# A change to a kernel

A Trainium2 kernel in Tile. Each change is traced through the code before it is run; then its result is given, and at the end why.

## The inputs

From the reference program:

~~~python
D_MODEL = 1024
BATCH = 1
SEQ = 1024
DEPTH = 1
GRID_W = 64
CTX_LEN = 256
N_MOD = 6
MLSTM_HEADS = 4
MLSTM_DQK = 128
MLSTM_DV = 256
MLSTM_CHUNK = 64
CONV_K = 5
DIFF_HEADS = 8
DIFF_HEAD_DIM = 64
Q_BLOCK = 128
ROPE_BASE = 10000.0
ROPE_AXIS_DIM = DIFF_HEAD_DIM // 2
ROPE_FREQS = ROPE_AXIS_DIM // 2
FFN_HIDDEN = -(-8 * D_MODEL // (3 * 256)) * 256
M_QK_W = MLSTM_HEADS * MLSTM_DQK
M_V_W = MLSTM_HEADS * MLSTM_DV
M_GATES = 4 * MLSTM_HEADS
DA_W = DIFF_HEADS * 2 * DIFF_HEAD_DIM
IN_SIZES = (M_QK_W, M_QK_W, M_V_W, M_V_W, M_GATES, DA_W, DA_W, DA_W, D_MODEL, D_MODEL)
IN_WIDTH = sum(IN_SIZES)
IN_SPLIT_POINTS = tuple(int(s) for s in np.cumsum(IN_SIZES)[:-1])
kernel_name = 'hybrid_mlstm_diffattn_dit_block'
_drawn_inputs = setup_inputs
def setup_inputs(seed: int = 0) -> dict:
    key = jax.random.key(seed)
    ks = jax.random.split(key, 32)
    def nrm(k, shape, s):
        return jax.random.normal(k, shape, jnp.float32) * s
    fg_base = jnp.linspace(3.0, 6.0, MLSTM_HEADS, dtype=jnp.float32)[None, :]
    b_gate = jnp.concatenate([
        nrm(ks[9], (DEPTH, MLSTM_HEADS), 0.1),
        fg_base + nrm(ks[10], (DEPTH, MLSTM_HEADS), 0.1),
        nrm(ks[11], (DEPTH, MLSTM_HEADS), 0.1),
        fg_base + nrm(ks[12], (DEPTH, MLSTM_HEADS), 0.1)], axis=-1)
    return {
        'x': nrm(ks[0], (BATCH, SEQ, D_MODEL), 1.0),
        'c': nrm(ks[1], (BATCH, D_MODEL), 1.0),
        'ctx': nrm(ks[2], (BATCH, CTX_LEN, D_MODEL), 1.0),
        'c_ctx': nrm(ks[3], (D_MODEL,), 1.0),
        'w_mod': nrm(ks[4], (DEPTH, D_MODEL, N_MOD * D_MODEL), D_MODEL ** -0.5),
        'b_mod': nrm(ks[5], (DEPTH, N_MOD * D_MODEL), 0.02),
        'norm1': 1.0 + nrm(ks[6], (DEPTH, D_MODEL), 0.02),
        'norm2': 1.0 + nrm(ks[7], (DEPTH, D_MODEL), 0.02),
        'w_in': nrm(ks[8], (DEPTH, D_MODEL, IN_WIDTH), D_MODEL ** -0.5),
        'b_gate': b_gate,
        'conv_w': nrm(ks[13], (DEPTH, CONV_K, 2 * M_QK_W), CONV_K ** -0.5),
        'conv_b': nrm(ks[14], (DEPTH, 2 * M_QK_W), 0.02),
        'mlstm_norm': 1.0 + nrm(ks[15], (DEPTH, M_V_W), 0.02),
        'q_norm': 1.0 + nrm(ks[16], (DEPTH, DIFF_HEAD_DIM), 0.02),
        'k_norm': 1.0 + nrm(ks[17], (DEPTH, DIFF_HEAD_DIM), 0.02),
        'lam_vecs': nrm(ks[18], (DEPTH, 4, DIFF_HEAD_DIM), 0.1),
        'diff_norm': 1.0 + nrm(ks[19], (DEPTH, 2 * DIFF_HEAD_DIM), 0.02),
        'w_branch_a': nrm(ks[20], (DEPTH, M_V_W, D_MODEL), M_V_W ** -0.5),
        'w_branch_b': nrm(ks[21], (DEPTH, DA_W, D_MODEL), DA_W ** -0.5),
        'w_out': nrm(ks[22], (DEPTH, D_MODEL, D_MODEL), D_MODEL ** -0.5),
        'w_ffn_in': nrm(ks[23], (DEPTH, D_MODEL, 2 * FFN_HIDDEN), D_MODEL ** -0.5),
        'w_ffn_out': nrm(ks[24], (DEPTH, FFN_HIDDEN, D_MODEL), FFN_HIDDEN ** -0.5),
    }
def setup_inputs(seed=0):
    import zlib
    import numpy as np
    out = dict(_drawn_inputs(seed))
    spreads = {}
    factors = {'norm1': 8.0,
     'norm2': 11.518,
     'conv_b': 200.0,
     'mlstm_norm': 94.022,
     'q_norm': 8.0,
     'k_norm': 8.0,
     'diff_norm': 80.003}
    for name, (base, spread) in spreads.items():
        noise = np.random.default_rng([zlib.crc32(name.encode()), seed]).standard_normal(out[name].shape)
        drawn = base * np.exp(spread * noise) if base else spread * noise
        out[name] = jnp.asarray(drawn.astype(out[name].dtype))
    for name, factor in factors.items():
        out[name] = (out[name] * factor).astype(out[name].dtype)
    return out
~~~

## The kernel

This version passes the check below. Parts that the changes do not touch are left out, as marked.

~~~python
import heapq
import math
from contextlib import ExitStack
import numpy as np
import concourse.bass as bass
import concourse.tile as tile
from concourse import mybir
F32 = mybir.dt.float32
F32R = mybir.dt.float32r
AF = mybir.ActivationFunctionType
ALU = mybir.AluOpType
AX = mybir.AxisListType
PSUM = bass.MemoryType.PSUM
DRAM = bass.MemoryType.DRAM
P = 128
D = 1024
S = 1024
CT = 256
KK = D // P
NT = S // P
NCT = CT // P
TOK = S + CT
NCH = TOK // P
MH = 4
# ... lines 25 to 29 left out
KEYS = TOK
# ... lines 31 to 45 left out
LB = 1
# ... lines 47 to 56 left out
KO = 1
KB = 1
# ... lines 59 to 66 left out
class Engine:
    def __init__(self, rec, name):
        self._rec, self._name = rec, name
    def __getattr__(self, func):
        return lambda *args, **kw: self._rec.add(self._name, func, args, kw)
class Recorder:
# ... lines 73 to 80 left out
    def clear(self):
        self.ops, self.preds, self.hist = [], [], {}
        self.in_order = 0
    @staticmethod
    def runs(off, dims):
        dims = [(s, c) for s, c in dims if c > 1 and s != 0]
        lo = off + sum(min(0, s * (c - 1)) for s, c in dims)
        hi = off + sum(max(0, s * (c - 1)) for s, c in dims) + 1
        n = 1
        while dims and dims[-1][0] == n:
            n *= dims.pop()[1]
        starts = [off]
        for s, c in dims:
            if s < 0 or len(starts) * c > 32:
                return lo, hi, ((lo, hi),)
            starts = [x + s * k for x in starts for k in range(c)]
        return lo, hi, tuple((x, x + n) for x in starts)
    @staticmethod
    def region(ap):
        dims = ap.ap
        if ap.space == DRAM:
            lo = ap.offset + sum(min(0, s * (n - 1)) for s, n in dims)
            hi = ap.offset + sum(max(0, s * (n - 1)) for s, n in dims) + 1
            return 0, 1, lo, hi, ((lo, hi),)
# ... lines 105 to 114 stand in the diff
        if "out" in kw:
            outs.append(kw["out"])
        else:
            outs.append(aps.pop(0))
        if "accum_out" in kw:
# ... lines 120 to 126 stand in the diff
                h = self.hist.setdefault(ap.name, [])
                keep = []
                shared = ap.space == PSUM
                for e in h:
                    if e[0] < p1 and p0 < e[1] and e[2] < f1 and f0 < e[3] and (
                            (len(runs) == 1 and len(e[6]) == 1)
                            or any(a < d and c < b for a, b in runs for c, d in e[6])):
                        other = shared and (e[5] == i or self.ops[e[5]][0] != eng)
                        if (wr or e[4] or other) and e[5] != i:
                            preds.add(e[5])
                        if wr and p0 <= e[0] and e[1] <= p1 and f0 <= e[2] and e[3] <= f1 and (
                                len(runs) == 1 or runs == e[6]):
                            continue
                    keep.append(e)
                keep.append((p0, p1, f0, f1, wr, i, runs))
# ... lines 142 to 147 stand in the diff
        for s, c in outs[0].ap[1:]:
            n *= c
        n_in = 1
        for s, c in ins[0].ap[1:] if ins else ():
            n_in *= c
        if eng == "tensor":
            if func == "transpose":
                return 0.109
            if ins[0].dtype == F32R and ins[0].shape[0] < P:
                return n / 4800 + 0.003
            if ins[0].dtype == F32R:
                return n / 2400 * (1 if n >= 256 else 4) + 0.003
            if outs[0].shape[0] < P:
                return n / 1200
            return max(n / 600 + 0.005, 0.22)
        if eng == "vector":
# ... lines 164 to 167 left out
            fast = len(wide) <= 1 and all(a.space != PSUM for a in ins + outs) and func != "reduce_max" and func != "reduce_sum"
            return 0.07 + (0.00052 if fast else 0.00104) * n + 0.06 * sum(a.size() == P for a in ins[1:])
        if eng == "scalar":
            return (0.05 if ins[0].space == PSUM else 0.094) + 0.00083 * n + (0.09 if "accum_out" in kw else 0.0) + 0.1 * sum(a.size() == P for a in ins[1:])
        if eng == "gpsimd":
            if func == "dma_start":
                return 1.08
            if func == "tensor_tensor":
                return (0.147 + (0.00211 if n < 1024 else 0.00167) * n) if kw["op"] != ALU.pow else 0.3 + 0.165 * n
            return 0.163 + 0.00083 * n + 0.08 * sum(a.size() == P for a in ins[1:])
        return outs[0].nbytes() / 360e3
    def order(self):
        ops, preds = self.ops, self.preds
        n = len(ops)
        succ = [[] for _ in range(n)]
        left = [len(p) for p in preds]
        for i, p in enumerate(preds):
# ... lines 185 to 190 left out
        taken = set()
# ... lines 192 to 197 left out
        while len(out) < n:
            best = None
            for e in free:
# ... lines 201 to 220 left out
                if best is None or t < best[0]:
                    best = (t, e, i, bool(av))
            t, e, i, from_av = best
            if turn and e == "sync":
                taken.add(turn.pop())
# ... lines 226 to 245 left out
        return [i for _, i in out]
    def flush(self):
        for i in self.order():
            eng, func, args, kw = self.ops[i][:4]
            getattr(getattr(self.nc, eng), func)(*args, **kw)
        self.clear()
class Slots:
    def __init__(self, pool, bufs, psum):
        self.pool, self.bufs, self.psum = pool, bufs, psum
        self.tags = {}
    def tile(self, shape, dtype, name, tag=None, bufs=None, size=0):
        tag = tag or name
        n = 1
        for d in shape[1:]:
            n *= d
        if tag not in self.tags:
            size = -(-n // 512) * 512 if self.psum else -(-max(n, size) // LINE) * LINE
            self.tags[tag] = [[self.pool.tile([P, size], dtype, name=f"{name}{i}", tag=f"{tag}_{i}", bufs=1)
                               for i in range(bufs or self.bufs)], 0, shape[0], n]
        t = self.tags[tag]
        buf = t[0][t[1] % len(t[0])]
        t[1] += 1
        v = buf[0:shape[0], 0:n]
        if len(shape) == 2:
            return v
        names = "abcd"[:len(shape) - 1]
        return v.rearrange("p (" + " ".join(names) + ") -> p " + " ".join(names),
                           **{x: d for x, d in zip(names[1:], shape[2:])})
class Net:
    def __init__(self, tc, a):
        self.tc, self.nc, self.a = tc, Recorder(tc.nc), a
        self.split_on = "gpsimd"
    def pool(self, st, name, bufs=1, space=None, side=None):
        kw = dict(name=name, bufs=1, side=side)
        if space != DRAM:
            kw["reuse_waits"] = "tile"
        if space is not None:
            kw["space"] = space
        p = st.enter_context(self.tc.tile_pool(**kw))
# ... lines 285 to 288 left out
    def split_w(self, pools, key, src, width, group=""):
# ... lines 290 to 298 left out
        hi = wp.tile([P, width], F32R, name="wh", tag=f"wh{group}{width}")
        lo = wp.tile([P, width], F32R, name="wl", tag=f"wl{group}{width}")
        if self.split_on == "scalar":
            nc.scalar.copy(hi, r)
        else:
            nc.gpsimd.tensor_scalar(out=hi, in0=r, scalar1=1.0, scalar2=1.0, op0=ALU.mult, op1=ALU.mult)
        nc.vector.tensor_tensor(out=lo, in0=r, in1=hi.bitcast(F32), op=ALU.subtract)
        return hi, lo
    def line_up(self, st):
        st.enter_context(self.tc.tile_pool(name="pad", bufs=1, side="right")).tile([P, LINE // 2], F32, name="pad")
    def constants(self, st):
        nc, a = self.nc, self.a
        c = self.cst = self.pool(st, "cst")
        self.ident = c.tile([P, P], F32, name="ident")
        nc.sync.dma_start(self.ident, a["k_ident"])
        self.sel = c.tile([P, 2], F32, name="sel")
        nc.sync.dma_start(self.sel, a["k_sel"])
        self.one = c.tile([P, 1], F32, name="one")
# ... lines 317 to 328 left out
    def mod_tile(self, wp, ps, t, bufs=4):
        nc = self.nc
        R = ps.tile([P, 512], F32, name="modR", tag="modR")
        for i in range(4):
            w = wp.tile([P, 2, 512], F32, name="wm", tag="wm", bufs=bufs)
            nc.sync.dma_start(w, self.a["w_mod"][t][:, 2 * i:2 * i + 2, :])
            for k in range(2):
                kk = 2 * i + k
                g = kk % 4
                nc.tensor.matmul(R[32 * g:32 * g + 32, :], self.cpad[:, kk, :], w[:, k, :],
                                 start=(kk < 4), stop=(kk >= 4), skip_group_check=True)
        rs = wp.tile([P, 512], F32, name="modRs", tag="modRs")
        nc.scalar.copy(rs, R)
# ... lines 342 to 349 left out
    def rstd_of(self, pool, ssq, n, count, scale=1.0):
# ... lines 351 to 356 left out
    def phase_norm1(self, wpools):
        nc, a = self.nc, self.a
        with ExitStack() as st:
# ... lines 360 to 364 left out
            self.X = ps.tile([P, 512], F32, name="X", bufs=1)
# ... lines 366 to 369 left out
            def unit(x, t0=0):
                ssq = p.tile([P, 1], F32, name="ssq", tag="ssq")
                nc.scalar.activation(self.XL[:, KK - 2:KK, t0 * P:t0 * P + 512], x.rearrange("p (a b) -> p a b", a=2),
                                     AF.Square, accum_out=ssq)
# ... lines 374 to 376 left out
            def turned(xs, kk):
                pt = ps.tile([P, len(xs) * P], F32, name="pt", tag="pt")
                for t, x in enumerate(xs):
                    nc.tensor.transpose(pt[:, t * P:(t + 1) * P], x[:, kk * P:(kk + 1) * P], self.ident)
# ... lines 381 to 390 left out
            for kk in range(KK):
                nc.scalar.copy(ct[:, kk, :], turned(cr, kk))
            def modulate(half):
                hs = slice(4 * half, 4 * half + 4)
# ... lines 395 to 398 left out
                for kk in range(4 * half, 4 * half + 4):
                    t, hi = ct[:, kk, :], self.CH[:, kk, :]
                    nc.scalar.activation(hi, t, AF.Identity, scale=self.gn[:, kk, 1:2], bias=self.mod[:, kk, 1:2])
                    nc.vector.tensor_scalar(out=t, in0=t, scalar1=self.gn[:, kk, 1:2],
                                            scalar2=self.mod[:, kk, 1:2], op0=ALU.mult, op1=ALU.add)
                    nc.gpsimd.tensor_tensor(out=self.CL[:, kk, :], in0=t, in1=hi.bitcast(F32), op=ALU.subtract)
            for i, m in enumerate((0, 2, 1, 3)):
# ... lines 406 to 418 left out
            for t0 in (0, 4):
# ... lines 420 to 422 left out
                for kk in range(KK):
                    pt = turned(xs, kk)
                    hi = self.XH[:, kk, sl]
# ... lines 426 to 430 left out
            for h in range(AH):
# ... lines 432 to 434 left out
                hd = dict(w=dw[h], B=p.tile([P, 2, CT], F32R, name="Bc", tag="Bc"),
                          V=p.tile([P, NCT, 2 * P], F32R, name="Vc", tag="Vc"))
                fin = [self.attn_proj(ps, p, hd, t, ctx=True) for t in range(NCT)]
# ... lines 438 to 456 left out
    def gates(self, wpools, ps, rows_out, p, qk, wk):
        nc, a, tc = self.nc, self.a, self.tc
        AT, ET = self.AT, self.ET
        wh, wl = self.w_first[0]
# ... lines 461 to 477 left out
        nc.scalar.activation(t1, t1, AF.Exp, scale=-1.0)
        nc.scalar.activation(t1, t1, AF.Ln, bias=1.0)
# ... lines 480 to 519 left out
        nc.scalar.activation(pr[:, 1, :], pr[:, 1, :], AF.Exp)
        t1v = t1.rearrange("p (c s) -> p c s", c=NCH)
        nc.vector.tensor_tensor(out=t1v, in0=av, in1=ML.unsqueeze(2).to_broadcast([R, NCH, P]), op=ALU.subtract)
        nc.scalar.activation(W1[R:P, :], t1, AF.Exp)
        em = bf
        nc.vector.tensor_tensor(out=em, in0=bf, in1=Mf, op=ALU.add)
        nc.scalar.activation(em, em, AF.Exp, scale=-1.0)
# ... lines 527 to 531 left out
        for c in range(NCH):
            pt = ps.tile([P, P], F32, name="gpt", tag="tr")
            nc.tensor.transpose(pt, W1[:, c * P:(c + 1) * P], self.ident)
            nc.vector.tensor_copy(AT[:, c, :, :], pt.rearrange("p (g r) -> p g r", g=4)[:, :, 0:4])
            pt2 = ps.tile([P, R], F32, name="gpt2", tag="tr")
            nc.tensor.transpose(pt2, em[:, c * P:(c + 1) * P], self.ident[0:R, 0:R])
            nc.vector.tensor_copy(ET[:, c, :, :], pt2.rearrange("p (g r) -> p g r", g=2)[:, :, 0:4])
    def qk_conv(self, wpools, ps, work, h, which, out):
        nc, a = self.nc, self.a
        ci = which * MH + h
        wh, wl = self.split_w(wpools, "qk", a["w_qk"][h, which], 1024, "o" if ci == MH and KO else "")
        whv, wlv = wh.rearrange("p (k m) -> p k m", k=KK), wl.rearrange("p (k m) -> p k m", k=KK)
        wpair = [(whv[:, kk, :], wlv[:, kk, :]) for kk in range(KK)]
        for T, ctx, dest in out:
            pre = work.tile([P, T + 4], F32, name="pre", tag="pre")
            nc.vector.memset(pre[:, 0:2], 0.0)
            nc.vector.memset(pre[:, T + 2:T + 4], 0.0)
            for t0 in range(0, T, 512):
                n = min(512, T)
                pj = ps.tile([P, n], F32, name="pj", tag="pj")
                self.mm3(pj, wpair, self.xpairs(t0, n, ctx))
                nc.scalar.copy(pre[:, 2 + t0:2 + t0 + n], pj)
            acc = dest
            cw = self.convw
            nc.vector.tensor_scalar(out=acc, in0=pre[:, 0:T], scalar1=cw[:, ci, 0:1], scalar2=cw[:, ci, 5:6],
                                    op0=ALU.mult, op1=ALU.add)
            for k in range(1, CONV):
                nc.vector.scalar_tensor_tensor(out=acc, in0=pre[:, k:k + T], scalar=cw[:, ci, k:k + 1], in1=acc,
                                               op0=ALU.mult, op1=ALU.add)
            nc.scalar.activation(pre[:, 0:T], dest, AF.Tanh)
            nc.vector.scalar_tensor_tensor(out=dest, in0=pre[:, 0:T], scalar=1.0, in1=dest, op0=ALU.add, op1=ALU.mult)
    def phase_mlstm(self, wpools, hA_d):
        nc, a = self.nc, self.a
        with ExitStack() as st:
            c = self.pool(st, "mc", side="right")
            self.AT = c.tile([P, NCH, 4, 4], F32, name="AT")
            self.ET = c.tile([P, NCH, 2, 4], F32, name="ET")
            self.PR = c.tile([P, 8, 2 * NCH], F32, name="PR")
# ... lines 570 to 575 left out
            rows = {"M": dr.tile([8, TOK], F32, name="Md"), "pr": dr.tile([8, 2 * NCH], F32, name="prd")}
# ... lines 577 to 591 left out
            for h in range(MH):
                v = self.mlstm_values(wpools, ps, j, slots, h) if h == 0 else None
                qT = qk.tile([P, S], F32, name="qT", tag="qT")
                kT = qk.tile([P, TOK], F32, name="kT", tag="kT")
                self.qk_conv(wpools, ps, wk, h, 1, [(CT, True, kT[:, 0:CT]), (S, False, kT[:, CT:TOK])])
                self.qk_conv(wpools, ps, wk, h, 0, [(S, False, qT)])
# ... lines 598 to 603 left out
            for _ in range(NG1):
                next(self.gates_left)
            nc.rank = 0.0
    def proj256(self, wpools, src, group=""):
        out = []
        for half in range(2):
            wh, wl = self.split_w(wpools, "v", src[half], 1024, group)
            whv, wlv = wh.rearrange("p (k m) -> p k m", k=4), wl.rearrange("p (k m) -> p k m", k=4)
            out += [(whv[:, kk, :], wlv[:, kk, :]) for kk in range(4)]
        return out
    def mlstm_values(self, wpools, ps, j, slots, h):
        nc, a = self.nc, self.a
        wv = self.proj256(wpools, a["w_v"][h]) if h else self.w_first[1]
        v = [None] * NCH
        order = [0, 1, 2, 9, 3, 8, 4, 7, 5, 6]
        for n in order:
# ... lines 620 to 623 left out
            vh, vl = v[n] = slots.pop(0)
            eng, r = nc.vector, pj
            if h == 0:
                eng, r = nc.gpsimd, j.tile([P, DV], F32, name="vr", tag="so", bufs=OB)
                nc.scalar.copy(r, pj)
            nc.scalar.copy(vh[:, 0:DV], pj)
            eng.tensor_tensor(out=vl[:, 0:DV], in0=r, in1=vh[:, 0:DV].bitcast(F32), op=ALU.subtract)
        slots += [v[n] for n in (0, 1, 5, 6, 4, 7, 3, 8, 2, 9)]
        return v
    def mlstm_head(self, wpools, ps, wk, v, j, h, qT, kT, rows, maskd, hA_d):
# ... lines 634 to 640 left out
        seq = [[0, 1] + list(range(2, NCH)), [1, 0] + list(range(NCH - 1, 1, -1))]
        C = [None, None]
        done = set()
        for s in range(NCH):
            for d in range(2):
                n = seq[d][s]
                r = d * 4 + h
                tok = slice(n * P, (n + 1) * P)
                if n >= NCT:
                    t = n - NCT
                    jt = slice(t * P, (t + 1) * P)
# ... lines 652 to 654 left out
                    nc.vector.scalar_tensor_tensor(out=z, in0=Mb, scalar=self.AT[:, n, d, h:h + 1], in1=maskd[:, d, :],
                                                   op0=ALU.subtract, op1=ALU.max)
                    nc.scalar.activation(z, z, AF.Exp, scale=-1.0)
                    nc.scalar.activation(Mb, Mb, AF.Exp, scale=-1.0, bias=self.PR[:, r, n:n + 1])
                    nc.vector.scalar_tensor_tensor(out=Mb, in0=Mb, scalar=sc, in1=qT[:, jt], op0=ALU.mult, op1=ALU.mult)
                    qi = self.parts(j, Mb, f"qi{d}")
                    if n not in done:
                        pS = ps.tile([P, P], F32, name="pS", tag="S", bufs=1)
                        nc.tensor.matmul(pS, kT[:, tok], qT[:, jt], start=True, stop=True)
                        nc.scalar.activation(sq[:, t, :], pS, AF.Copy, scale=sc)
# ... lines 665 to 672 left out
                    if n not in done:
                        done.add(n)
                        nc.scalar.activation(hs[:, t, :], pn[:, 0:DV], AF.Copy, scale=den)
# ... lines 676 to 679 left out
                if s < NCH - 1:
                    pk = ps.tile([P, P], F32, name="pk", tag="tr")
                    nc.tensor.transpose(pk, kT[:, tok], self.ident)
                    kw = [j.tile([P, P], F32R, name="kw", tag=f"kw{x}{d}", bufs=KB) for x in "hl"]
                    wk_n = self.AT[:, n, 2 + d, h:h + 1]
                    nc.scalar.activation(kw[0], pk, AF.Copy, scale=wk_n)
                    nc.vector.scalar_tensor_tensor(out=kw[1], in0=pk, scalar=wk_n, in1=kw[0].bitcast(F32),
                                                   op0=ALU.mult, op1=ALU.subtract)
                    pC = ps.tile([P, DV + 2], F32, name="pC", tag="pC", bufs=1)
                    self.mm3(pC, [kw], [v[n]])
                    if C[d] is None:
                        Cn = j.tile([P, DV + 2], F32, name="Cn", tag=f"C{d}", bufs=1)
                        nc.vector.tensor_copy(Cn, pC)
                    else:
                        Cn = C[d][0]
                        nc.vector.scalar_tensor_tensor(out=Cn, in0=Cn, scalar=self.PR[:, r, NCH + n:NCH + n + 1],
                                                       in1=pC, op0=ALU.mult, op1=ALU.add)
                    C[d] = Cn, None
                    if seq[d][s + 1] >= NCT:
                        Cp = [j.tile([P, DV + 2], F32R, name="Cp", tag=f"C{x}{d}", bufs=1) for x in "hl"]
                        nc.scalar.copy(Cp[0], Cn)
                        nc.gpsimd.tensor_tensor(out=Cp[1], in0=Cn, in1=Cp[0].bitcast(F32), op=ALU.subtract)
                        C[d] = Cn, Cp
    def parts(self, j, x, tag):
        nc = self.nc
        hi = j.tile([P, P], F32R, name="hi", tag=tag + "h", bufs=HB2)
        lo = j.tile([P, P], F32R, name="lo", tag=tag + "l", bufs=LB)
        nc.scalar.copy(hi, x)
        nc.gpsimd.tensor_tensor(out=lo, in0=x, in1=hi.bitcast(F32), op=ALU.subtract)
        return hi, lo
    def mlstm_out(self, ps, wk, j, h, t, wo, hs, mn, hA_d):
# ... lines 711 to 714 left out
        nc.scalar.activation(so, po, AF.Tanh, scale=0.5)
# ... lines 716 to 719 left out
        nc.scalar.activation(jk, hs[:, t, :], AF.Square, accum_out=ssq)
# ... lines 721 to 723 left out
        for m in range(2):
            nc.tensor.transpose(pt[:, m, :], so[:, m * P:(m + 1) * P], self.ident)
        stg = j.tile([P, 2, P], F32, name="stg", tag="stg")
        nc.scalar.copy(stg, pt)
        nc.sync.dma_start(hA_d[2 * h:2 * h + 2, :, t * P:(t + 1) * P].rearrange("m p s -> p m s"), stg)
    def attn_constants(self, st):
# ... lines 730 to 732 left out
        self.ac = dict(dn=dn, nlam=nlam)
    def attn_tables(self, qk, t):
# ... lines 735 to 749 left out
        lv = t.tile([P, 4, HD], F32, name="lv", tag="pre", size=S + 4)
# ... lines 751 to 755 left out
        nc.vector.reduce_sum(l2, pr, axis=AX.X)
        nc.scalar.activation(l2, l2, AF.Exp)
        nc.vector.tensor_tensor(out=nlam, in0=l2[:, 1:2], in1=l2[:, 0:1], op=ALU.subtract)
        nc.vector.tensor_scalar(out=nlam, in0=nlam, scalar1=-LAM_INIT, scalar2=None, op0=ALU.add)
    def phase_attn(self, hA_d, hB_d):
        nc, a = self.nc, self.a
        with ExitStack() as st:
# ... lines 763 to 768 left out
            raw = self.pool(wst, "araw", side="right", bufs=2)
            wp = self.pool(wst, "aw", side="right", bufs=4)
            fp = self.pool(wst, "af", side="right", bufs=1)
            self.ps = ps
            self.X = ps.tile([P, 512], F32, name="X")
            self.gate_pools = fp, fp, fp, ps, "pp"
            fill = {"gate": self.gates_left, "mod": self.mod_fill(lambda: (fp, ps, "pp"))}
            def filler(kind, rank):
                nc.rank = rank
                next(fill[kind], None)
            nc.rank = -3.0
            heads = {0: self.attn_head(kv, 0)}
            self.split_on = "scalar"
            heads[0]["w"] = self.attn_weights((raw, wp), 0)
            self.split_on = "gpsimd"
# ... lines 784 to 792 stand in the diff
            lag()
            nc.rank = -1.5
            nextw = self.attn_weights((raw, wp), 1)
            for i in range(NG2):
                filler("gate", -1.0)
            G = AH * NT
            nc.rank = -2.0
            q = self.attn_query(j, heads[0], 0)
            cur = self.attn_scores(j, heads[0], q)
            q = self.attn_query(j, heads[0], 1)
            tail = lag = None
            for g in range(G):
                h, qt = divmod(g, NT)
                if qt == 0 and h + 1 < AH:
                    nc.rank = g + 0.4
                    heads[h + 1] = self.attn_head(kv, h + 1)
                    heads[h + 1]["w"] = nextw
                    todo = list(range(NT))
                nex = None
                if g + 1 < G:
                    hd = heads[(g + 1) // NT]
                    nc.rank = g + RK[0]
                    nex = self.attn_scores(j, hd, q)
                if g + 2 < G:
                    nc.rank = g + RK[2]
                    q = self.attn_query(j, heads[(g + 2) // NT], (g + 2) % NT)
                nc.rank = g + RK[3]
                fin = self.attn_values(j, heads[h], h, qt, cur, hB_d)
# ... lines 821 to 823 left out
                tail = fin
                if h + 1 < AH:
                    for _ in range(PROJ[qt]):
                        nc.rank = g + RK[5]
                        fin = self.attn_proj(ps, j, heads[h + 1], todo.pop(0))
                        if lag:
                            lag()
                        lag = fin
# ... lines 832 to 834 left out
                    for _ in range(MODS[qt]):
# ... lines 836 to 840 left out
                    for _ in range(GATE[qt]):
                        filler("gate", g + RK[6])
                else:
                    for _ in range(BR[qt]):
                        filler("branch", g + BRK)
                cur = nex
                if g == G - NT - 1:
                    for f in fill.values():
                        for _ in f:
# ... lines 850 to 856 left out
                    self.merge_pools(wst, ps, "pp", 3, 3)
# ... lines 858 to 865 left out
    def mod_fill(self, pools):
        nc, a = self.nc, self.a
        todo = []
        def column():
            u, acc = todo.pop(0)
# ... lines 871 to 874 left out
        for u in range(16, 48):
# ... lines 876 to 880 left out
            nc.vector.reduce_sum(acc, w.rearrange("p k m -> p m k"), axis=AX.X)
# ... lines 882 to 886 left out
        fp, ps, tag = pools()
        nc.vector.scalar_tensor_tensor(out=self.gn[:, :, 2], in0=self.mod[:, 32:40, 0], scalar=1.0,
                                       in1=self.cols[:, 56:64], op0=ALU.add, op1=ALU.mult)
        for gi, u0 in ((0, 16), (1, 40)):
            pt = ps.tile([KK, P], F32, name="mpt", tag=tag)
            nc.tensor.transpose(pt, self.mod[:, u0:u0 + KK, 0], self.ident)
            gr = fp.tile([KK, P], F32, name="mgr", tag="macc")
            nc.scalar.copy(gr, pt)
            nc.sync.dma_start(self.g_d[gi].rearrange("(k m) -> k m", k=KK), gr)
        yield
    def gate_fill(self):
        nc, a = self.nc, self.a
        for which, src in enumerate((a["w_ga"], a["w_gb"])):
            for m in range(KK):
                w = self.kpairs(self.split_w(self.gate_pools[:2], "ga", src[m], 1024))
                for half in range(2):
# ... lines 903 to 906 left out
                    nc.scalar.activation(tg, pg, AF.Tanh, scale=0.5)
# ... lines 908 to 913 left out
    def attn_head(self, kv, h):
        hd = dict(
            B=kv.tile([P, 2, KEYS], F32R, name="B", tag="B"),
            V=kv.tile([P, NCH, 2 * P], F32R, name="V", tag="V"),
            RQ=kv.tile([P, NT, P], F32, name="RQ", tag="RQ", bufs=1),
            rq=kv.tile([P, NT, 2], F32, name="rq", tag="rq", bufs=1))
        self.nc.gpsimd.dma_start(hd["B"][:, :, S:KEYS], self.Bc_d[h])
        self.nc.gpsimd.dma_start(hd["V"][:, NT:NCH, :], self.Vc_d[h])
        return hd
# ... lines 923 to 927 left out
    def attn_proj(self, ps, j, hd, t, ctx=False, pp=None):
# ... lines 929 to 931 left out
        if pp is None:
            pp = ps.tile([P, 384], F32, name="pp", tag="pp")
        self.mm3(pp[:, o:384], self.xpairs(t * P, P, ctx), hd["w"])
        V = hd["V"]
        nc.scalar.copy(V[:, t, 0:P], pp[:, 256:384])
        nc.vector.tensor_tensor(out=V[:, t, P:2 * P], in0=pp[:, 256:384], in1=V[:, t, 0:P].bitcast(F32), op=ALU.subtract)
        g0 = o // HD
        qk = j.tile([P, 4, HD], F32, name="qk", tag="qk")
        nc.scalar.copy(qk[:, g0:4, :], pp[:, o:256].rearrange("p (g f) -> p g f", f=HD))
# ... lines 941 to 943 left out
        nc.vector.reduce_sum(ssq[:, g0:4], sq[:, g0:4, :], axis=AX.X)
# ... lines 945 to 947 left out
        two = lambda x: x.unsqueeze(2).to_broadcast([P, 2, 2, HD])
        grp = lambda x: x.rearrange("p (w s) f -> p w s f", w=2)
        if not ctx:
            C2, S2 = self.ac["C2"], self.ac["S2"]
            nc.gpsimd.tensor_scalar(out=hd["rq"][:, t, :], in0=rs[:, 0:2], scalar1=HD ** -0.5, scalar2=1.0,
                                    op0=ALU.mult, op1=ALU.mult)
            qs = j.tile([P, 4, HD], F32, name="qs", tag="qs", bufs=1)
            nc.scalar.copy(qs.rearrange("p g (a b f) -> p (g a) b f", a=2, b=2)[:, :, ::-1, :],
# ... lines 956 to 958 left out
            nc.gpsimd.tensor_tensor(out=hd["RQ"][:, t, :].rearrange("p (g f) -> p g f", g=2), in0=qk[:, 0:2, :],
                                    in1=qs[:, 0:2, :], op=ALU.add)
            nc.gpsimd.tensor_tensor(out=qk[:, 2:4, :], in0=qk[:, 2:4, :], in1=qs[:, 2:4, :], op=ALU.add)
        else:
            nc.gpsimd.tensor_tensor(out=qk[:, 2:4, :], in0=qk[:, 2:4, :],
                                    in1=self.ac["kg"].unsqueeze(1).to_broadcast([P, 2, HD]), op=ALU.mult)
        def finish():
            kd = j.tile([P, 2, 2, HD], F32, name="kd", tag="kd", bufs=1)
            for s in range(2):
                nc.scalar.activation(kd[:, s, :, :], qk[:, 2 + s, :].unsqueeze(1).to_broadcast([P, 2, HD]), AF.Copy,
                                     scale=rs[:, 2 + s:3 + s])
            pk = self.X[:, 256:512].rearrange("p (s m) -> p s m", s=2)
            for s in range(2):
                nc.tensor.transpose(pk[:, s, :], kd[:, s, :, :].rearrange("p a f -> p (a f)"), self.ident)
            B = hd["B"][:, :, t * P:(t + 1) * P]
            nc.scalar.copy(B, pk)
# ... lines 975 to 997 stand in the diff
        for s in range(2):
            nc.gpsimd.tensor_scalar(out=qd[:, s], in0=hd["RQ"][:, qt, s * HD:(s + 1) * HD].unsqueeze(1)
                                    .to_broadcast([P, 2, HD]), scalar1=hd["rq"][:, qt, s:s + 1], scalar2=1.0,
                                    op0=ALU.mult, op1=ALU.mult)
        pq = self.X[:, 256:512].rearrange("p (s m) -> p s m", s=2)
        for s in range(2):
            nc.tensor.transpose(pq[:, s, :], qd[:, s, :, :].rearrange("p a f -> p (a f)"), self.ident)
        Ah = j.tile([P, 2, P], F32R, name="Ah", tag="Ah")
        Al = j.tile([P, 2, P], F32R, name="Al", tag="Al")
# ... lines 1007 to 1022 stand in the diff
        w = cur["e"]
        nc.vector.scalar_tensor_tensor(out=w, in0=e2, scalar=cf, in1=w, op0=ALU.mult, op1=ALU.add)
        return cur
    def attn_values(self, j, hd, h, qt, cur, hB_d):
# ... lines 1027 to 1039 stand in the diff
                                 stop=(half == 1 and k == NCH - 1))
        o = j.tile([P, P], F32, name="o", tag="o")
        nc.scalar.copy(o, po[:, P:2 * P])
        nc.vector.tensor_tensor(out=o, in0=po[:, 0:P], in1=o, op=ALU.add)
        jk = j.tile([P, 4, HD], F32, name="sq", tag="sq", bufs=1).rearrange("p g f -> p (g f)")[:, 0:P]
        ssq = j.tile([P, 1], F32, name="ossq", tag="ossq")
        nc.scalar.activation(jk, o, AF.Square, accum_out=ssq)
        z1 = cur["z"]
        ez = j.tile([P, 1], F32, name="ez", tag="ez")
        nc.vector.tensor_scalar(out=ez, in0=z1, scalar1=z1, scalar2=EPS, op0=ALU.mult, op1=ALU.mult)
        r = j.tile([P, 1], F32, name="orr", tag="orr")
        nc.vector.scalar_tensor_tensor(out=r, in0=ssq, scalar=1.0 / P, in1=ez, op0=ALU.mult, op1=ALU.add)
        nc.gpsimd.tensor_tensor(out=r, in0=r, in1=self.phalf[:, 0:1], op=ALU.pow)
        nc.gpsimd.tensor_scalar(out=o, in0=o, scalar1=r, scalar2=1.0, op0=ALU.mult, op1=ALU.mult)
        def finish():
            pt = self.X[:, 0:P]
            nc.tensor.transpose(pt, o, self.ident)
            stg = j.tile([P, P], F32, name="ostg", tag="ostg")
            nc.scalar.activation(stg, pt, AF.Copy, scale=self.ac["dn"])
# ... lines 1059 to 1063 left out
    def load_h(self, pool, src, kk, eng):
        nc = self.nc
        r = self.mp[0].tile([P, S], F32, name="hraw", tag="wr1024")
        nc.sync.dma_start(r, src[kk])
        hi = pool.tile([P, S], F32R, name="hh", tag=f"hh{kk}")
        lo = pool.tile([P, S], F32R, name="hl", tag=f"hl{kk}")
        nc.scalar.copy(hi, r)
        eng.tensor_tensor(out=lo, in0=r, in1=hi.bitcast(F32), op=ALU.subtract)
        return hi, lo
# ... lines 1073 to 1095 left out
    def phase_merge(self, st, hB_d):
# ... lines 1097 to 1099 left out
        with ExitStack() as st2:
# ... lines 1101 to 1103 left out
            for _ in self.fill["branch"]:
# ... lines 1105 to 1115 left out
            for m in range(KK):
                w = self.kpairs(self.split_w((raw, wp), "m", a["w_b"][m], 1024) if m >= 2 else wb[m])
                for half in range(2):
# ... lines 1119 to 1127 left out
                    hi = yh[:, half, m // 4, m % 4, :]
                    nc.scalar.activation(hi, ya, AF.Copy, scale=0.5)
                    nc.vector.scalar_tensor_tensor(out=yl[:, half, m // 4, m % 4, :], in0=ya, scalar=0.5,
                                                   in1=hi.bitcast(F32), op0=ALU.mult, op1=ALU.subtract)
# ... lines 1132 to 1138 left out
    def phase_out(self, yh, yl, w0, fw):
        nc, a = self.nc, self.a
        with ExitStack() as st:
# ... lines 1142 to 1154 left out
            def half_tile(t, half):
                hs = slice(half * 512, half * 512 + 512)
# ... lines 1157 to 1161 left out
            for i in range(NT + lead):
# ... lines 1163 to 1173 left out
                nc.scalar.activation(jk, x1[t], AF.Square, accum_out=ssq)
# ... lines 1175 to 1179 left out
                for k4 in range(0, KK, 4):
                    pt = ps.tile([P, 4, P], F32, name="pt2", tag="pt2")
                    xt = j.tile([P, 4, P], F32, name="xt2", tag="xt2")
                    for k in range(4):
                        nc.tensor.transpose(pt[:, k, :], jk[:, (k4 + k) * P:(k4 + k + 1) * P], self.ident)
# ... lines 1185 to 1187 left out
                    hi, lo = (y[:, t // 4, k4 // 4, :, (t % 4) * P:(t % 4 + 1) * P] for y in (yh, yl))
                    nc.scalar.copy(hi, xt)
                    nc.vector.tensor_tensor(out=lo, in0=xt, in1=hi.bitcast(F32), op=ALU.subtract)
    def half_pair(self, fw):
        return [fw.tile([P, 4, P], F32R, name=f"fw{x}", tag=f"fw{x}") for x in "hl"]
    def split_half(self, fw, src, neg=False):
# ... lines 1194 to 1196 left out
        if neg:
            nc.scalar.activation(h, r, AF.Copy, scale=-1.0)
            nc.vector.scalar_tensor_tensor(out=l, in0=r, scalar=-1.0, in1=h.bitcast(F32), op0=ALU.mult, op1=ALU.subtract)
        else:
            nc.scalar.copy(h, r)
            nc.vector.tensor_tensor(out=l, in0=r, in1=h.bitcast(F32), op=ALU.subtract)
# ... lines 1203 to 1210 left out
    def ffn_plain(self, hid, t, xh, xl, ps, bufs, sa, uo):
# ... lines 1212 to 1216 left out
        pb = ps.tile([P, 512], F32, name="pb", tag="B", bufs=bufs)
# ... lines 1218 to 1220 left out
    def phase_ffn_in(self, xh, xl, fw, est):
# ... lines 1222 to 1229 left out
        def split(dst, src):
            nc.scalar.copy(dst[0], src)
            nc.vector.tensor_tensor(out=dst[1], in0=src, in1=dst[0].bitcast(F32), op=ALU.subtract)
        def combine(ps, j):
            t4 = [ps.tile([P, 512], F32, name="t4", tag="CD"[i % 2]) for i in range(4)]
            for i in range(4):
                b = [j.tile([P, 512], F32, name="xs", tag=("p1", "u2")[n // 2]) for n in range(4)]
                for n, x in enumerate((X11, X12, X21, X22)):
# ... lines 1238 to 1240 left out
                nc.vector.tensor_tensor(out=b11, in0=b12, in1=b11, op=ALU.subtract)
                nc.gpsimd.tensor_tensor(out=b12, in0=b22, in1=b12, op=ALU.subtract)
                nc.vector.tensor_tensor(out=b22, in0=b22, in1=b11, op=ALU.subtract)
                nc.vector.tensor_tensor(out=t4[i], in0=b22, in1=b21, op=ALU.subtract)
# ... lines 1245 to 1249 left out
        def seven(hid, raw, ps, j):
# ... lines 1251 to 1255 left out
            nc.gpsimd.tensor_tensor(out=s2, in0=s1, in1=a11, op=ALU.subtract)
            nc.gpsimd.tensor_tensor(out=a21, in0=a11, in1=a21, op=ALU.subtract)
            nc.gpsimd.tensor_tensor(out=s4, in0=a12, in1=s2, op=ALU.subtract)
            uo = j.tile([P, S], F32, name="uo", tag="uo")
            bank = lambda n: ps.tile([P, 512], F32, name="p" + n.lower(), tag=n)
            keep = lambda n, **kw: j.tile([P, 512], F32, name=n, tag=n, **kw)
            pA, pB, pC, pD = bank("A"), bank("B"), bank("C"), bank("D")
            self.mm3(pA, self.split_half(fw, a11), X11)
            p1 = keep("p1")
            nc.scalar.copy(p1, pA)
# ... lines 1266 to 1268 left out
            self.mm3(pA, self.split_half(fw, a12), X21, first=False, skip_group_check=True)
# ... lines 1270 to 1276 left out
            nc.scalar.copy(p5, pC)
            nc.gpsimd.tensor_tensor(out=u3, in0=u3, in1=p5, op=ALU.add)
            self.mm3(pD, self.split_half(fw, a22, neg=True), T4, first=False, skip_group_check=True)
# ... lines 1280 to 1282 left out
            self.mm3(pC, self.split_half(fw, s4), X22, first=False, skip_group_check=True)
# ... lines 1284 to 1291 left out
        with ExitStack() as st:
# ... lines 1293 to 1295 left out
            for hid, t in ((0, 1), (1, 0), (1, 1)):
                self.ffn_plain(hid, t, xh, xl, ps, 2, j.tile([P, 512], F32, name="sa", tag="sa"),
                               j.tile([P, 512], F32, name="uh", tag="uo", size=S))
# ... lines 1299 to 1306 left out
    def phase_ffn_out(self, out):
# ... lines 1308 to 1310 left out
        with ExitStack() as st:
# ... lines 1312 to 1319 left out
            for pi, np_ in enumerate(parts):
# ... lines 1321 to 1329 left out
                for t in range(NT):
# ... lines 1331 to 1334 left out
                    for half in range(2):
# ... lines 1336 to 1344 left out
                        last = pi == len(parts) - 1
# ... lines 1346 to 1397 left out
    row = np.repeat(np.arange(rows, dtype=np.float32), 64)
# ... lines 1399 to 1415 left out
def arrange(inputs):
# ... lines 1417 to 1437 left out
    A["convw"] = np.concatenate([f["conv_w"][0].T.reshape(8, P, CONV), f["conv_b"][0].reshape(8, P, 1)],
                                axis=2).transpose(1, 0, 2)
# ... lines 1440 to 1476 left out
~~~

## The check

Each version is built for the chip and then run in the instruction-level simulator with its race detector on. The run must end, and the outputs must be finite and agree with the reference within bounds. A version can fail by a data race, a semaphore race, a deadlock, NaN or inf, wrong values, a read of memory that it has not written, or a refusal by the build. The simulator fills memory that was never written with NaN and refuses most reads of bytes that still belong to an earlier tile. Tile gives a tile its slot at its first write; tiles of one tag take their slots in the order in which the code first writes them, while other ready work may be reordered; a deadlock over slots is found when the kernel is built.

## Change 1, to the kernel above

~~~diff
--- before.py
+++ after.py
@@ -105,10 +105,13 @@
         p0 = ap.start_partition()
         row = dims[0][0]
         off = ap.offset - p0 * row
+        r = Recorder.runs(off, dims[1:])
         if ap.space == PSUM:
-            return 0, P, 0, 4096, ((0, 4096),)
-        return (p0, p0 + dims[0][1]) + Recorder.runs(off, dims[1:])
+            lo, hi = r[0] // 512 * 512, -(-r[1] // 512) * 512
+            return 0, P, lo, hi, ((lo, hi),)
+        return (p0, p0 + dims[0][1]) + r
     def add(self, eng, func, args, kw):
+        after = kw.pop("after", None)
         aps = [v for v in args if isinstance(v, bass.AP)]
         named = [k for k in kw if isinstance(kw[k], bass.AP)]
         outs = []
@@ -120,7 +123,7 @@
             outs.append(kw["accum_out"])
         ins = aps + [kw[k] for k in named if k not in ("out", "accum_out")]
         i = len(self.ops)
-        preds = set()
+        preds = set() if after is None else {after}
         for wr, group in ((False, ins), (True, outs)):
             for ap in group:
                 p0, p1, f0, f1, runs = self.region(ap)
@@ -142,6 +145,7 @@
                 self.hist[ap.name] = keep
         self.ops.append((eng, func, args, kw, self.rank, self.cost(eng, func, outs, ins, kw)))
         self.preds.append(preds)
+        return i
     @staticmethod
     def cost(eng, func, outs, ins, kw):
         n = 1
@@ -784,9 +788,11 @@
             nc.sync.dma_start(cs2, self.cs_d)
             self.ac.update(C2=cs2[:, 0], S2=cs2[:, 1])
             lag = None
+            S = ps.tile([P, 2 * KEYS], F32, name="S", tag="S")
             for t in range(NT):
                 nc.rank = -3.0
-                fin = self.attn_proj(ps, j, heads[0], t, pp=None if t % 3 == 0 else self.big())
+                fin = self.attn_proj(ps, j, heads[0], t,
+                                     pp=None if t % 4 == 0 else S[:, t % 4 * 512:t % 4 * 512 + 384])
                 if lag:
                     lag()
                 lag = fin
@@ -975,23 +981,6 @@
             for s, r in ((0, slice(64, 128)), (1, slice(0, 64))):
                 nc.vector.tensor_tensor(out=B[r, s], in0=pk[r, s], in1=B[r, s].bitcast(F32), op=ALU.subtract)
         return finish
-    def qk_products(self, Sc, q, B):
-        nc = self.nc
-        chunks = [(c, min(512, KEYS - c)) for c in range(0, KEYS, 512)]
-        for s in range(2):
-            for c, n in chunks:
-                nc.tensor.matmul(Sc[s][:, c:c + n], q[0][:, s, :], B[:, s, c:c + n], start=True, stop=False)
-        for c, n in chunks:
-            for s in range(2):
-                r = slice(64 * s, 64 * s + 64)
-                nc.tensor.matmul(Sc[s][:, c:c + n], q[1][r, s, :], B[r, s, c:c + n], start=False, stop=True)
-    def soft_exp(self, j, Sc, out, s):
-        nc = self.nc
-        nb = j.tile([P, 1], F32, name="nb", tag=f"nb{s}")
-        nc.vector.reduce_max(nb, Sc, axis=AX.X, negate=True)
-        zz = j.tile([P, 1], F32, name="zz", tag=f"zz{s}")
-        nc.scalar.activation(out, Sc, AF.Exp, bias=nb, scale=1.0, accum_out=zz)
-        return zz
     def attn_query(self, j, hd, qt):
         nc = self.nc
         qd = j.tile([P, 2, 2, HD], F32, name="qd", tag="qd", bufs=1)
@@ -1007,16 +996,31 @@
         nc.scalar.copy(Ah, pq)
         nc.vector.tensor_tensor(out=Al, in0=pq, in1=Ah.bitcast(F32), op=ALU.subtract)
         return Ah, Al
-    def big(self):
-        return self.ps.tile([P, 3 * 512], F32, name="T", tag="T", bufs=2)[:, 0:KEYS]
+    def scores(self):
+        self.S = self.ps.tile([P, 2 * KEYS], F32, name="S", tag="S")
+        return [self.S[:, s * KEYS:(s + 1) * KEYS] for s in range(2)]
     def attn_scores(self, j, hd, q):
-        nc = self.nc
-        Sc = [self.big() for _ in range(2)]
-        self.qk_products(Sc, q, hd["B"])
+        nc, B = self.nc, hd["B"]
+        S = self.scores()
+        chunks = [[(0, 512), (512, 512), (1024, 256)], [(256, 512), (768, 512), (0, 256)]]
+        last = None
+        for s in range(2):
+            for c, n in chunks[s]:
+                last = nc.tensor.matmul(S[s][:, c:c + n], q[0][:, s, :], B[:, s, c:c + n], start=(s, n) != (1, 256),
+                                        stop=False, skip_group_check=n == 256, after=last if (s, n) == (1, 256) else None)
+        for both in zip(*chunks):
+            for s, (c, n) in enumerate(both):
+                r = slice(64 * s, 64 * s + 64)
+                nc.tensor.matmul(S[s][:, c:c + n], q[1][r, s, :], B[r, s, c:c + n], start=False, stop=True,
+                                 skip_group_check=n == 256, after=last)
+        nb = j.tile([P, 2], F32, name="nb", tag="nb")
+        nc.vector.reduce_max(nb, self.S.rearrange("p (s k) -> p s k", s=2), axis=AX.X, negate=True)
         e = j.tile([P, KEYS], F32, name="e", tag="e")
-        cur = dict(e=e, z=self.soft_exp(j, Sc[0], e, 0))
         e2 = j.tile([P, KEYS], F32, name="e2", tag="e2", bufs=1)
-        z2 = self.soft_exp(j, Sc[1], e2, 1)
+        z = [j.tile([P, 1], F32, name="zz", tag=f"zz{s}") for s in range(2)]
+        for s, x in enumerate((e, e2)):
+            nc.scalar.activation(x, S[s], AF.Exp, bias=nb[:, s:s + 1], scale=1.0, accum_out=z[s])
+        cur, z2 = dict(e=e, z=z[0]), z[1]
         cf = j.tile([P, 1], F32, name="cf", tag="cf")
         nc.vector.reciprocal(cf, z2)
         nc.vector.tensor_scalar(out=cf, in0=cf, scalar1=cur["z"], scalar2=self.ac["nlam"], op0=ALU.mult, op1=ALU.mult)
@@ -1027,13 +1031,15 @@
         nc = self.nc
         w = cur["e"]
         po = self.X[:, 0:256]
-        T = self.big()
-        for k in range(NCH):
-            nc.tensor.transpose(T[:, k * P:(k + 1) * P], w[:, k * P:(k + 1) * P], self.ident)
         wh = j.tile([P, KEYS], F32R, name="wTh", tag="wTh", bufs=1)
         wl = j.tile([P, KEYS], F32R, name="wTl", tag="wTl", bufs=1)
-        nc.scalar.copy(wh, T)
-        nc.vector.tensor_tensor(out=wl, in0=T, in1=wh.bitcast(F32), op=ALU.subtract)
+        for c in range(0, KEYS, 512):
+            n = min(512, KEYS - c)
+            T = self.ps.tile([P, n], F32, name="T", tag="T")
+            for k in range(0, n, P):
+                nc.tensor.transpose(T[:, k:k + P], w[:, c + k:c + k + P], self.ident)
+            nc.scalar.copy(wh[:, c:c + n], T)
+            nc.vector.tensor_tensor(out=wl[:, c:c + n], in0=T, in1=wh[:, c:c + n].bitcast(F32), op=ALU.subtract)
         for half, x in enumerate((wh, wl)):
             for k in range(NCH):
                 nc.tensor.matmul(po, x[:, k * P:(k + 1) * P], hd["V"][:, k, :], start=(half == 0 and k == 0),
~~~

### Trace

1. The diff, hunk by hunk.
- `region`: a PSUM access is now widened to 512-element bounds instead of the fixed `0..4096`.
- `add`: pops `after`, seeds `preds` with it, returns the op index.
- `phase_attn`: a new PSUM tile `S` of `[P, 2 * KEYS]`, tag "S"; `pp` becomes a 384-column slice of it for `t % 4 != 0`.
- `qk_products`, `soft_exp` and `big` (tag "T", 3 banks, `bufs=2`) are removed.
- `scores`, `attn_scores`: both score halves share tag "S"; new chunk lists, `start` flags, `skip_group_check`, `after`; one `reduce_max` into `nb` of `[P, 2]`.
- `attn_values`: tag "T" becomes `[P, n]` with n at most 512, default `bufs`.

2. PSUM space. KEYS = 1024 + 256 = 1280, so "S" holds 2560 fp32 columns, 10240 bytes, 5 banks. Before: X 1 bank, "T" 2 × 3 banks, "pp" one bank per buffer. With `bufs` = b for `ps`, X and "pp" take the default, so 2b + 6 ≤ 8 gives b = 1. After: X 1, "pp" 1, "S" 5, "T" 1 (first call n = 512, size 512): 8 banks, 16384 bytes of 16384. The line creating `ps` and any other tags of `merge_pools` are left out; a further tag would already have overflowed the old 8. The total fits exactly, and `scores()` returns the same buffer every call (`t[1] % 1`).

3. Remaining callers. `big` was called in the three places the diff rewrites; `self.ps = ps` still exists. `after` is popped before `kw` is stored, so `flush` never passes it on.

4. Recorder regions. An fp32 access at columns f0..f1 maps to its banks, so any two accesses to one bank of one tensor overlap. For tiles of one bank (X, "pp", "T") the region is 0..512, as coarse as before. For a partition-offset output such as `R[32 * g:...]`, `off = ap.offset - p0 * row` removes the partition part. Since `wr` on either side adds a pred, all writes to one bank keep code order; `other` orders readers on different engines. Only cross-bank order within "S" is loosened.

5. Projection prologue. t = 1, 2, 3 use columns 512..896, 1024..1408, 1536..1920 (banks 1, 2, 3); t = 5, 6, 7 repeat them; t = 0, 4 use "pp". Each slice lies within one bank. `attn_proj` reads `pp[:, o:384]` only after `mm3` writes it; the rewrite at t = 5 overlaps the reads of t = 1 in bank 1 and gets them as preds.

6. First matmul loop, by column of "S".
- s=0: 0..512 (bank 0, start), 512..1024 (bank 1, start), 1024..1280 (bank 2 lower half, start, since (0, 256) ≠ (1, 256)).
- s=1, base 1280: c=256 gives 1536..2048 (bank 3, start), c=768 gives 2048..2560 (bank 4, start), c=0 gives 1280..1536 (bank 2 upper half, `start=False`).
No output crosses a bank. Key columns for s=1 cover 0..1280 and match `B[:, s, c:c + n]`.

7. Does the unstarted matmul add onto stale data? The Trainium skill, "PSUM — Partial Sum Buffer", states that a first matmul clears the written-bits of the whole 2 KiB bank on the quadrants it writes, and that a later unflagged matmul overwrites where the bit is clear; it names this idiom for groups on disjoint columns. The s=0 write at 1024..1280 has M = 128 (`q[0][:, s, :]` is `[P, P]`), so all four quadrants of bank 2 are cleared. It precedes the s=1 write by the bank-2 write pred. Columns 1280..1536 are therefore overwritten, on g = 0 (where the prologue left data at 1280..1408), on a middle g, and on g = G − 1 alike. No other started matmul hits bank 2 between: the prologue's t = 6 is earlier in code and bank-ordered, and in the main loop `attn_proj` uses "pp". The second loop's writes then find bits set and add: bank 2 lower gets hi then lo for s=0, upper for s=1.

8. Second loop, row tiles. Order: (s0, bank 0), (s1, bank 3), (s0, bank 1), (s1, bank 4), (s0, bank 2), (s1, bank 2). `r` = 0..64 for s=0 and 64..128 for s=1, so K = 64 and the two sit in different row tiles. In the old code each s had its own PSUM tile. Now the last pair writes the same bank.
- (s0): `q[1][0:64, 0, :]`, output 1024..1280, all 128 partitions.
- (s1): `q[1][64:128, 1, :]`, output 1280..1536, all 128 partitions.

9. Does anything keep that pair apart in time? The Trainium skill, "PSUM — Partial Sum Buffer", states that different row tiles may not access one bank at the same time, that software must synchronise them, and that such writes into one bank and quadrant raise the collision error. The Trainium skill, "TensorE: Matmul & The Clock Gate", states that matmuls in distinct row groups run concurrently, a few nanoseconds apart; start and end order are kept, but the spans overlap. The recorder's bank-2 pred and `after=last` only fix emission order in `flush`; no semaphore is created by them. Tile gives these two TensorE instructions, which write one tile, queue order only, and that does not suffice across row tiles of one tiling mode in one bank and quadrant. `skip_group_check=n == 256` concerns accumulation groups, not timing. Both operands are ready once `last` is issued, and every second-loop matmul waits only on `last` and earlier bank writes, so the pair is emitted adjacent or nearly so. Should the scheduler slot another matmul between them, there is still no wait. The pair is an unordered bank conflict, present in the first `attn_scores` call and in every later one.

10. Softmax reads. `reduce_max` on `p (s k) -> p s k` reads 2560 columns, all written in step 6, one PSUM input; its region spans banks 0..4. `activation` on `S[0]` covers banks 0..2, `S[1]` banks 2..4, both on ScalarE, after the reduce through `nb`. `nb[:, s:s + 1]` is written before the read. The next call's matmuls wait on these reads by overlap; with one buffer, `nex` is written after the exps of `cur`, which were issued inside the previous call, so no cycle forms.

11. `attn_values`. c = 0, 512, 1024 with n = 512, 512, 256; the single "T" bank is rewritten after the ScalarE copy and VectorE subtract of the previous chunk, and those two are ordered by `other` and by `wh`. All 1280 columns of `wh`, `wl` are written before the `po` matmuls. `po` lives in X, a different bank.

12. Weighing. Space closes at exactly 8 banks, accumulation closes through the started matmul on 1024..1280, and the reads are covered. The open fault is step 9: two row tiles writing bank 2 of "S" with queue order only, certain on every schedule and met at the first score tile. How the builder treats that pair at build time is not printed; on the printed lines the forecast is a PSUM bank conflict reported as a data race.

Verdict before the run: it fails with a data race (chance of passing: 36 in 100).

### Result

The version failed with a data race.

~~~text
PsumBankConflict: PSUM bank conflict (core 0): PE WRITE(S0_6604) and the earlier PE WRITE(S0_6604) both use PSUM bank 3, partitions 0-31, and nothing orders them: the earlier instruction is PE instruction #4025 and engine PE is only synchronized with PE instructions through #4012. PSUM collision: two Tensor Engine matmuls from different row tiles (stationary operands at SBUF partitions 0 and 64, tiling mode 64x128) write the same PSUM bank quadrant (partitions 0-127 and 0-127) without ordering. The PE array runs different row tiles of one tiling mode concurrently; on trn2 this is NRT error 1004 (PSUM_COLLISION) at 4 or more fp32 columns per matmul and silently wrong sums at 1-2 columns.
Prior Instruction I-7104 :  PE Matmult out=[dt.float32@S0_6604_set+1024:[[2560, 128], [1, 256]]] in=[dt.float32r@B0_6588_set+1024:[[2560, 64], [1, 256]], dt.float32r@Al0_6622_set:[[256, 64], [1, 128]]] start_tensor_calc=False stop_tensor_calc=True tile_size=(64, 128) tile_position=(0, 0) 
Current Instruction I-7105 :  PE Matmult out=[dt.float32@S0_6604_set+1280:[[2560, 128], [1, 256]]] in=[dt.float32r@B0_6588_set+165120:[[2560, 64], [1, 256]], dt.float32r@Al0_6622_set+16512:[[256, 64], [1, 128]]] start_tensor_calc=False stop_tensor_calc=True tile_size=(64, 128) tile_position=(64, 0)  update:S[PE_49]+=12
~~~

## Trying a fix

Step 9 found it: I-7104 writes S0 from +1024 with stationary rows 0 to 63, and I-7105 from +1280 with rows 64 to 127. Both lie in S's third bank, PSUM bank 3; PE's own synchronization reaches only #4012. The pair must not use different row tiles with nothing ordering them.

~~~diff
--- before.py
+++ after.py
@@ -1011,5 +1011,5 @@
         for both in zip(*chunks):
             for s, (c, n) in enumerate(both):
-                r = slice(64 * s, 64 * s + 64)
+                r = slice(64 * s, 64 * s + 64) if n > 256 else slice(0, P)
                 nc.tensor.matmul(S[s][:, c:c + n], q[1][r, s, :], B[r, s, c:c + n], start=False, stop=True,
                                  skip_group_check=n == 256, after=last)
~~~

Both shared-bank products now use all 128 rows, so queue order suffices; the other four chunks keep separate banks. `Al` holds its low part in both halves, because `qd` is broadcast before the transpose, and `B` holds high and low parts. The sum only gains the low-by-low term. Space stays at 8 banks. The risk is a later fault in the unstarted group or the single buffers, hidden by the early stop. Chance of passing: 77 in 100.

The patched version passed the check.

The run confirms that the collision is gone, that the values still agree, and that no later fault in the unstarted group or the single buffers shows in the simulator; the patched version was not run on a chip. The patch cures the fault: the shared bank no longer has two row tiles. It gives up the 64-row tiles for that pair alone, and the shared tile and single `reduce_max` stay. No other printed place needs the same mend.

## Why change 1 failed

The deciding rule stands in the message and in the pages cited at step 9: different row tiles of one tiling mode may not write one PSUM bank and quadrant at once. `after=last` fixes only emission order, and disjoint columns do not help. The removed `qk_products` used the same slicing, but each s had its own tile from `big()`. A chip would be harmed: the message gives error 1004 at 4 or more fp32 columns, and these write 256 (not run on a chip).

The trace in hindsight. Steps 8 and 9 decided it: they found the pair at columns 1024..1280 and 1280..1536 with queue order only. One clause of step 9 is false: the second-loop matmuls do not wait only on `last` and earlier bank writes. They also read `q[1]` (`Al`), which VectorE writes after `Ah` and which the first loop never reads, so issuing `last` does not make it ready. Both matmuls of the pair wait on the same `Al` write, so this puts no wait between them and the conclusion stands. The message's bank 3 is a physical number; the trace's bank 2 counts from the start of "S". Step 2 inferred `bufs` = 1 for `ps` from left-out lines; the kernel built, so the space fit. Step 12's doubt is settled: the build let the pair through and the simulator reported it. Step 7's unstarted matmul is unchanged in the patched version, which agreed with the reference in the simulator.

To carry over. When PSUM tiles are merged so that two outputs share a bank, list every matmul that writes the shared bank and compare the start partitions and row counts of its operands. Writes from different row tiles of one tiling mode into one bank and quadrant are not made safe by queue order or by disjoint columns.
